# A change to a kernel

A Trainium2 kernel in raw Bass. Each change is traced through the code before it is run; then its result is given, and at the end why.

## The inputs

From the reference program:

~~~python
D_MODEL = 4096
BATCH = 1
SEQ = 256
DEPTH = 1
D_MIX = D_MODEL
MLSTM_WIDTH = D_MIX // 2
MLSTM_HEADS = 4
MLSTM_V_DIM = MLSTM_WIDTH // MLSTM_HEADS
MLSTM_QK_DIM = MLSTM_V_DIM // 2
MLSTM_QK_WIDTH = MLSTM_HEADS * MLSTM_QK_DIM
MLSTM_CHUNK = 64
CONV_WIDTH = 4
NSA_WIDTH = D_MIX - MLSTM_WIDTH
NSA_HEAD_DIM = 128
NSA_HEADS = NSA_WIDTH // NSA_HEAD_DIM
NSA_KV_GROUPS = 4
NSA_HPG = NSA_HEADS // NSA_KV_GROUPS
NSA_KV_WIDTH = NSA_KV_GROUPS * NSA_HEAD_DIM
CMP_BLOCK = 32
CMP_STRIDE = 16
SLC_BLOCK = 64
SLC_TOP_N = 16
WINDOW = 512
QUERY_BLOCK = 64
FORCE_BONUS = 1000.0
REL_BUCKETS = 32
REL_MAX_EXACT = REL_BUCKETS // 2
REL_MAX_DISTANCE = 1024
RMS_EPS = 1e-6
NEG_LOGIT = -1e30
SPLIT_SIZES = (
    MLSTM_QK_WIDTH, MLSTM_QK_WIDTH, MLSTM_WIDTH, MLSTM_WIDTH, MLSTM_WIDTH,
    MLSTM_HEADS, MLSTM_HEADS,
    NSA_WIDTH,
    NSA_KV_WIDTH, NSA_KV_WIDTH,
    NSA_KV_WIDTH, NSA_KV_WIDTH,
    NSA_KV_WIDTH, NSA_KV_WIDTH,
    3 * NSA_HEADS,
    NSA_WIDTH,
)
def setup_inputs(seed: int = 0) -> dict:
    key = jax.random.key(seed)
    ks = jax.random.split(key, 16)
    nrm = jax.random.normal
    f32 = jnp.float32
    return {
        "x": nrm(ks[0], (BATCH, SEQ, D_MODEL), f32),
        "norm_gain": 1.0 + 0.02 * nrm(ks[1], (D_MODEL,), f32),
        "w_in": nrm(ks[2], (D_MODEL, IN_COLS), f32) * D_MODEL ** -0.5,
        "w_conv": nrm(ks[3], (CONV_WIDTH, 2 * MLSTM_QK_WIDTH), f32) * CONV_WIDTH ** -0.5,
        "b_igate": 0.1 * nrm(ks[4], (MLSTM_HEADS,), f32),
        "b_fgate": 3.0 + 0.5 * nrm(ks[5], (MLSTM_HEADS,), f32),
        "mlstm_norm_gain": 1.0 + 0.02 * nrm(ks[6], (MLSTM_WIDTH,), f32),
        "cmp_k_pos": 0.1 * nrm(ks[7], (CMP_BLOCK, NSA_HEAD_DIM), f32),
        "cmp_k_w1": nrm(ks[8], (CMP_BLOCK, NSA_HEAD_DIM, NSA_HEAD_DIM), f32) * (CMP_BLOCK * NSA_HEAD_DIM) ** -0.5,
        "cmp_k_w2": nrm(ks[9], (NSA_HEAD_DIM, NSA_HEAD_DIM), f32) * NSA_HEAD_DIM ** -0.5,
        "cmp_v_pos": 0.1 * nrm(ks[10], (CMP_BLOCK, NSA_HEAD_DIM), f32),
        "cmp_v_w1": nrm(ks[11], (CMP_BLOCK, NSA_HEAD_DIM, NSA_HEAD_DIM), f32) * (CMP_BLOCK * NSA_HEAD_DIM) ** -0.5,
        "cmp_v_w2": nrm(ks[12], (NSA_HEAD_DIM, NSA_HEAD_DIM), f32) * NSA_HEAD_DIM ** -0.5,
        "rel_bias": 0.5 * nrm(ks[13], (REL_BUCKETS, NSA_HEADS), f32),
        "w_out": nrm(ks[14], (D_MIX, D_MODEL), f32) * D_MIX ** -0.5,
        "final_norm_gain": 1.0 + 0.02 * nrm(ks[15], (D_MODEL,), f32),
    }
def setup_inputs(seed=0):
    import zlib
    import numpy as np
    out = dict(_drawn_inputs(seed))
    spreads = {}
    factors = {'norm_gain': 3.787,
     'b_igate': 8.0,
     'mlstm_norm_gain': 7.184,
     'cmp_k_pos': 8.0,
     'cmp_k_w1': 2.716,
     'cmp_k_w2': 2.771,
     'cmp_v_pos': 5.289,
     'final_norm_gain': 2.826}
    for name, (base, spread) in spreads.items():
        noise = np.random.default_rng([zlib.crc32(name.encode()), seed]).standard_normal(out[name].shape)
        drawn = base * np.exp(spread * noise) if base else spread * noise
        out[name] = jnp.asarray(drawn.astype(out[name].dtype))
    for name, factor in factors.items():
        out[name] = (out[name] * factor).astype(out[name].dtype)
    return out
~~~

## The kernel

This version passes the check below. Parts that the changes do not touch are left out, as marked.

~~~python
import math
from contextlib import ExitStack
import numpy as np
import concourse.bass as bass
from concourse import mybir
F32 = mybir.dt.float32
F32R = mybir.dt.float32r
ALU = mybir.AluOpType
ACT = mybir.ActivationFunctionType
AX = mybir.AxisListType.X
P = 128
T = 256
TT = T // P
D = 4096
KT_IN = D // P
BW = 512
PAIRS = KT_IN // 2
RING = 4
LOADED = 32
LOOKAHEAD = 3
HEADS_M, QK_M, V_M = 4, 256, 512
GROUPS, HPG, DH = 4, 4, 128
HEADS_A = GROUPS * HPG
N_CMP, CMP_L, CMP_S = 15, 32, 16
BUCKETS = 32
EPS = 1e-6
NEG = -1e30
# ... lines 28 to 33 left out
N_IF, N_GATE = 2 * HEADS_M, 3 * HEADS_A
N_SMALL = N_IF + N_GATE
B_KV, B_Q0, B_NSA, B_MLSTM, B_OUT = 0, 6, 7, 15, 30
# ... lines 37 to 42 left out
def mixed_block():
    steps, extras = [], list(range(EXTRA))
    for c in range(PAIRS):
        if c % 2 == 1 or c >= 2 * SMALL_PAIRS:
            steps.append((extras.pop(0), None))
        steps.append((None, c))
# ... lines 49 to 65 stand in the diff
    def enter(self, i, per):
# ... lines 67 to 72 left out
        return v if self.i is None else self.i * self.per + v
# ... lines 74 to 80 stand in the diff
            return ctx.enter_context(nc.sbuf_tensor(name, [parts, cols], dt))
        def sem(name):
            return ctx.enter_context(nc.semaphore(name))
# ... lines 84 to 93 left out
        lhs_hi = sb("lhs_hi", KT_IN * T, F32R)[:, :].rearrange("p (k t) -> p k t", t=T)
# ... lines 95 to 104 left out
        lhs_lo = nc.alloc_sbuf_tensor_at("lhs_lo", [P, KT_IN * T], F32R, offset=lhs_lo_start)[
# ... lines 106 to 109 left out
        w_split = sb("w_split", 2 * RING * 2 * BW, F32R)[:, :].rearrange("p (s c) -> p s c", s=2)
        w_hi, w_lo = w_split[:, 0], w_split[:, 1]
# ... lines 112 to 124 stand in the diff
                for j, part in enumerate(("hi", "lo"))] for i, kind in enumerate("kv")]
# ... lines 126 to 129 left out
        Z = 32
        stage = at("stage", Z, TT * BW)[:, :].rearrange("p (a c) -> p a c", a=TT)
        ebuf = at("ebuf", Z + 4, TT * BW)[:, :].rearrange("p (a c) -> p a c", a=TT)
        gate_buf = at("gate_buf", Z + 8, TT * BW)[:, :].rearrange("p (a c) -> p a c", a=TT)
        toe = at("toe", Z + 12, HPG * T)
        v_split = at("v_split", Z + 16, 2 * 2 * TT * BW, F32R)[:, :].rearrange(
            "p (s j a c) -> p s j a c", s=2, j=2, a=TT)
        v_hi, v_lo = v_split[:, 0], v_split[:, 1]
# ... lines 138 to 149 stand in the diff
        conv_in = at("conv_in", Z + 16, 4 * PADT)[:, :].rearrange("p (c t) -> p c t", t=PADT)
# ... lines 151 to 168 left out
        hid_e = at("hid_e", Z + 40.5, 2 * 64)
# ... lines 170 to 180 stand in the diff
        w2, b_if = const["w2"], const["b_if"]
        bias_c = const["bias_c"].rearrange("p (a n h) -> p a n h", a=TT, h=HEADS_A)
# ... lines 183 to 201 left out
        acc = [[bank("acc_a0"), bank("acc_a1")], [bank("acc_b0"), bank("acc_b1")]]
# ... lines 203 to 208 stand in the diff
        half_in = sem("half_in")
# ... lines 210 to 212 left out
        consts_in = sem("consts_in")
# ... lines 214 to 223 left out
        pre_pe, pre_dve, pre_act, pre_pool = [sem(f"pre_{e}") for e in ("pe", "dve", "act", "pool")]
        ht_ready = sem("ht_ready")
        ht_hi = sem("ht_hi")
        ht_lo = sem("ht_lo")
# ... lines 228 to 238 left out
        pt_hi_done = sem("pt_hi_done")
        pt_lo_done = sem("pt_lo_done")
        o_ready = sem("o_ready")
        o_done = sem("o_done")
# ... lines 243 to 248 stand in the diff
        nm_done = sem("nm_done")
# ... lines 250 to 270 left out
        ym_done = sem("ym_done")
# ... lines 272 to 285 left out
        Y_COLS = D // 4
        LAST = (N_OUT - 1) * BW
        XC = 512
        T_CK, T_CV, T_SK, T_WK, T_AQ, T_MQK = 0, 1, 2, 3, 4, 8
# ... lines 290 to 295 left out
        def _(sp):
# ... lines 297 to 319 left out
            sp.dma_start(slot_of(0, 0, 1), w_all[0:P, 0:BW]).then_inc(half_in, 16)
# ... lines 321 to 331 left out
            fetch_xt(6)
# ... lines 333 to 338 stand in the diff
                fetch_x(i)
# ... lines 340 to 347 left out
            for t, done in enumerate((y0_done, y1_done)):
                for i in range(4):
                    cols = slice(i * Y_COLS, (i + 1) * Y_COLS)
                    sp.wait_ge(done, i + 1)
                    if (t, i) == (0, 3):
                        sp.wait_ge(y0_last, 1)
# ... lines 354 to 356 left out
        def _(pe):
            extra = 0
            def passes(dst, a, b, start, stop):
                pe.matmul(dst, a[0], b[0], start=start, stop=False)
                pe.matmul(dst, a[0], b[1], start=False, stop=False)
                return pe.matmul(dst, a[1], b[0], start=False, stop=stop)
            def two_products(dst, n, a, both, start, stop):
                pe.matmul(dst[:, 0:2 * n], a[0], both, start=start, stop=False)
                return pe.matmul(dst[:, 0:n], a[1], both[:, 0], start=False, stop=stop)
# ... lines 366 to 389 left out
            def transpose_stage(event, b):
                pe.wait_ge(acc0_free, b + 1)
                pe.wait_ge(acc1_free, b + 1)
                if not isinstance(event, int) or event > 0:
                    pe.wait_ge(tr_lo, event)
                for cc in range(4):
                    for t in range(TT):
                        o = (cc % 2) * T + t * P
                        last = pe.transpose((bv, bx)[cc // 2][:, o:o + P],
                                            stage[:, t, cc * P:(cc + 1) * P], ident)
                last.then_inc(tr_done, 1)
# ... lines 401 to 403 left out
            def early_pair(c):
# ... lines 405 to 427 left out
                pe.wait_ge(ht_hi, c)
# ... lines 429 to 431 left out
                pe.wait_ge(ht_lo, c + 1)
# ... lines 433 to 439 left out
                early_pair(c)
# ... lines 441 to 447 stand in the diff
                    for k in range(SMALL_K):
                        kk = i * SMALL_K + k
                        col = (q % RING) * 2 * BW + k * N_SMALL
# ... lines 451 to 455 left out
            def compressor_pair(q, j, i):
                for m in range(CMP_PL):
                    at_ = i * CMP_PL + m
                    cols = slice((q % RING) * 2 * BW, (q % RING + 1) * 2 * BW)
# ... lines 460 to 542 left out
            stream(5, 1, {1: [window_key_block]})
# ... lines 544 to 554 stand in the diff
                            for m in (k_hi, k_lo)]
                    passes(halves(bx)[:, :, 0:n], q, keys, True, True)
# ... lines 557 to 590 stand in the diff
                for n in range(2):
                    stream(b + n, 1 - n, {s - n * PAIRS: f for s, f in pieces.items()
                                          if n * PAIRS <= s < (n + 1) * PAIRS})
            with pe.Fori(0, GROUPS - 1) as g:
                group(g)
            group(GROUPS - 1)
            def spread_m():
                pe.wait_ge(m_spread, 1)
                for i in range(HEADS_M * TT):
                    last = pe.matmul((by, bz)[i // 4][:, (i % 4) * P:(i % 4 + 1) * P],
# ... lines 601 to 630 left out
            def head(h, blocks, last={}):
                pieces = head_pieces(h)
# ... lines 633 to 661 stand in the diff
                pair(B_OUT + 1, c, 1, ((acc0_free, B_OUT), (acc1_free, B_OUT)))
# ... lines 663 to 681 left out
        def _(act):
            chain = Count()
            extra = 0
            def link(ins):
                chain.n += 1
                ins.then_inc(act_chain, 1)
                act.wait_ge(act_chain, chain.value())
# ... lines 689 to 712 left out
            def transposed(event, dst):
                act.wait_ge(tr_done, event + 1)
                act.activation(dst(0), tiles(bv[:, :]), ACT.Copy)
                act.activation(dst(1), tiles(bx[:, :]), ACT.Copy).then_inc(tr_hi, 1)
            def staged_values(b, dst):
                act.wait_ge(acc1_free, b + 1)
                act.wait_ge(acc0_free, b + 1)
                act.activation(dst, stage[:, :, :], ACT.Copy).then_inc(v_split_hi, 1)
            act.wait_ge(warm_set, 1)
            act.activation(spare[:, 1:2], warm[:, 0:1].bitcast(F32), ACT.Copy)
            def first_hi(c):
# ... lines 724 to 726 left out
                for kk in (2 * c, 2 * c + 1):
                    last = act.activation(lhs_hi[:, kk, :], x_t[:, kk, :], ACT.Copy,
# ... lines 729 to 736 stand in the diff
                                          ACT.Copy, scale=gain_mix[:, kk:kk + 1])
                last.then_inc(ht_hi, 1)
            act.wait_ge(half_in, 16)
            act.activation(w_hi[:, 0:BW], w_raw[:, 0:BW], ACT.Copy).then_inc(half_hi, 1)
            act.wait_ge(w_loaded[0], LOADED)
            act.activation(w_hi[:, BW:2 * BW], w_raw[:, BW:2 * BW], ACT.Copy).then_inc(hi_done, 1)
# ... lines 743 to 746 left out
            for c in range(PAIRS):
# ... lines 748 to 750 left out
                if c >= PAIRS - 8:
                    i, t = divmod(c - (PAIRS - 8), 2)
                    act.wait_ge(x_in[2 * i], 16)
# ... lines 754 to 760 stand in the diff
            act.dma_start(toe[:, :], toe_bias[:, 0:HPG * T]).then_inc(toe_in, 16)
            def positions_hi():
                act.activation(cin[0][0][:, GROUPS * T:], pos_t[:, 0:CMP_L], ACT.Copy)
                act.activation(cin[1][0][:, GROUPS * T:], pos_t[:, CMP_L:2 * CMP_L], ACT.Copy
                               ).then_inc(pre_act, 1)
# ... lines 766 to 769 left out
            def small_exponentials():
                act.wait_ge(pre_dve, 4)
                act.activation(g_sig[:, :, :], small[:, :, N_IF:], ACT.Exp, scale=-1.0
                               ).then_inc(pre_act, 1)
                link(act.activation(log_f[:, :, :], f_abs[:, :, :], ACT.Exp, scale=-1.0))
                act.activation(log_f[:, :, :], log_f[:, :, :], ACT.Ln, bias=1.0
                               ).then_inc(pre_act, 1)
            def hidden_exponentials():
                act.wait_ge(pre_dve, 5)
                act.activation(hid_e[:, :], hid[:, :], ACT.Exp, scale=-1.0).then_inc(pre_act, 1)
# ... lines 780 to 786 stand in the diff
                               ).then_inc(pre_act, 1)
# ... lines 788 to 807 left out
            act.wait_ge(v_split_lo, 2)
# ... lines 809 to 815 stand in the diff
                        act.activation(halves(lg)[:, b, 0:n], halves(lg)[:, b, 0:n], ACT.Exp,
                                       bias=nmax[:, 1 + b:2 + b], accum_out=rsum[:, 1 + b:2 + b])
# ... lines 818 to 828 stand in the diff
                def gate_exp():
                    act.wait_ge(acc1_free, 2 * g + (B_NSA + 1))
                    act.wait_ge(acc0_free, 2 * g + (B_NSA + 1))
                    act.activation(ebuf[:, :, :], gate_buf[:, :, :], ACT.Exp, scale=-1.0
                                   ).then_inc(az_e, 1)
                def next_bias():
                    act.wait_ge(l_done, g * UNITS + UNITS)
                    act.dma_start(toe[:, :], toe_bias[:, bass.ds((g + 1) * HPG * T, HPG * T)]
                                  ).then_inc(toe_in, 16)
                entries = [(2, lambda: transposed(g + T_AQ, lambda i: q_hi[:, 2 * i:2 * i + 2, :])),
                           (16, take_gate), (17, gate_exp)]
                for u in range(UNITS):
# ... lines 841 to 846 stand in the diff
            def group(g, last=False):
                b, pieces = 2 * g + B_NSA, group_pieces(g, last)
                for n in range(2):
                    stream(b + n, {s - n * PAIRS: f for s, f in pieces.items()
                                   if n * PAIRS <= s < (n + 1) * PAIRS}, first=True)
                act.wait_ge(tr_done, g + (T_AQ + 1))
                take(b + 1, 0, stage[:, 0, :])
# ... lines 854 to 902 left out
            def head(h, blocks, last={}):
                b, pieces = 4 * h + B_MLSTM, head_pieces(h)
                pieces[3] = {1: [lambda: silu_gate(h)]}
                for c, late in last.items():
                    pieces[2].setdefault(c, []).extend(late)
                stage_free = ((tr_done, h + (T_MQK + 1)), (v_split_lo, h + 3), None,
                              (mz_done, h + 1))
                for n in range(blocks):
                    stream(b + n, pieces.get(n))
                    if stage_free[n] is not None:
                        act.wait_ge(*stage_free[n])
                    take(b + n, 1 - n % 2, stage[:, 0, :])
# ... lines 915 to 964 left out
        def _(dve):
            chain = Count()
            extra = 0
            def link(ins):
                chain.n += 1
                ins.then_inc(dve_chain, 1)
                dve.wait_ge(dve_chain, chain.value())
# ... lines 972 to 1006 left out
            def sigmoid(ready, buf, done, slots):
                flat_buf = flat(buf)
                def piece(i):
                    if i == 0:
                        dve.wait_ge(*ready)
                        link(dve.tensor_scalar(flat_buf, flat_buf, 1.0, None, ALU.add))
                    part = flat_buf[:, i * 256:(i + 1) * 256]
                    last = dve.reciprocal(part, part)
                    if i == 3:
                        last.then_inc(done, 1)
                return [(n, lambda i=i: piece(i)) for i, n in enumerate(slots)]
# ... lines 1018 to 1023 left out
            def first_lo(c):
                if c == 0:
                    dve.wait_ge(first_x_hi, 1)
                else:
                    dve.wait_ge(ht_hi, c)
                for kk in (2 * c, 2 * c + 1):
                    last = dve.scalar_tensor_tensor(
                        lhs_lo[:, kk, :], x_t[:, kk, :], gain_t[:, kk:kk + 1],
                        lhs_hi[:, kk, :].bitcast(F32), ALU.mult, ALU.subtract)
# ... lines 1033 to 1038 stand in the diff
                        lhs_lo[:, kk, :], (by, bz)[c % 2][:, k * T:(k + 1) * T],
                        gain_mix[:, kk:kk + 1], lhs_hi[:, kk, :].bitcast(F32), ALU.mult,
                        ALU.subtract)
                last.then_inc(ht_lo, 1)
# ... lines 1043 to 1049 left out
            dve.tensor_tensor(w_lo[:, 0:BW], w_raw[:, 0:BW], w_hi[:, 0:BW].bitcast(F32),
                              ALU.subtract).then_inc(half_lo, 1)
            dve.wait_ge(hi_done, 1)
            dve.tensor_tensor(w_lo[:, BW:2 * BW], w_raw[:, BW:2 * BW],
                              w_hi[:, BW:2 * BW].bitcast(F32), ALU.subtract).then_inc(lo_done, 1)
# ... lines 1055 to 1058 left out
            for c in range(PAIRS):
# ... lines 1060 to 1066 stand in the diff
            take(0, 0, stage[:, 1, :])
            def positions_lo():
                dve.wait_ge(pre_act, 2)
# ... lines 1070 to 1100 left out
            def hidden():
# ... lines 1102 to 1115 left out
                for j in range(2):
                    last = dve.tensor_scalar(hid[:, j * 64:(j + 1) * 64],
                                             hid[:, j * 64:(j + 1) * 64], hid_b[:, j:j + 1], None,
# ... lines 1119 to 1124 stand in the diff
                dve.scalar_tensor_tensor(log_f[:, :, :], small[:, :, HEADS_M:N_IF], 0.0,
# ... lines 1126 to 1129 left out
            def decay_columns():
                dve.wait_ge(pre_pe, 3)
                link(dve.tensor_copy(f_cum[:, :, :], bx[:, 0:8].rearrange("p (a h) -> p a h", a=TT)))
                dve.tensor_tensor(a_col[:, :, :], small[:, :, 0:HEADS_M], f_cum[:, :, :],
                                  ALU.subtract).then_inc(pre_dve, 1)
# ... lines 1135 to 1142 stand in the diff
                dve.tensor_tensor_scan(m_row[:, :], a_row[:, :], a_row[:, :], 0.0, ALU.max,
# ... lines 1144 to 1170 left out
            dve.wait_ge(v_split_lo, 2)
# ... lines 1172 to 1178 stand in the diff
                        dve.wait_ge(toe_in, g * 16 + 16)
                    dve.wait_ge(s_ready, g * UNITS + u + 1)
# ... lines 1181 to 1189 left out
                    link(dve.scalar_tensor_tensor(lg_c, by[:, NP16:NP16 + N_CMP], DH ** -0.5, lg_c,
                                                  ALU.mult, ALU.add))
# ... lines 1192 to 1205 stand in the diff
                    link(dve.reciprocal(coef[:, :], rsum[:, :]))
                    link(dve.tensor_tensor(coef[:, :], coef[:, :], flat(g_sig)[
                        :, bass.ds(3 * (g * HPG + hh) + t * N_GATE, 3)], ALU.mult))
                    for b in range(2):
                        dve.tensor_scalar(halves(lg)[:, b, 0:n], halves(lg)[:, b, 0:n],
                                          coef[:, 1 + b:2 + b], None, ALU.mult)
                    dve.scalar_tensor_tensor(lg[:, 512:512 + N_CMP], lg[:, 512:512 + N_CMP],
# ... lines 1213 to 1234 stand in the diff
            def group(g):
                b, pieces = 2 * g + B_NSA, group_pieces(g)
                for n in range(2):
                    stream(b + n, {s - n * PAIRS: f for s, f in pieces.items()
                                   if n * PAIRS <= s < (n + 1) * PAIRS}, first=True)
                dve.wait_ge(tr_done, g + (T_AQ + 1))
                take(b + 1, 0, stage[:, 1, :])
# ... lines 1242 to 1244 left out
            chain.leave(GROUPS - 1)
# ... lines 1246 to 1251 stand in the diff
                for i, bk in enumerate((by, bz)):
# ... lines 1253 to 1332 left out
            def head(h, blocks, last={}):
                b, pieces = 4 * h + B_MLSTM, head_pieces(h)
                for c, late in last.items():
                    pieces[2].setdefault(c, []).extend(late)
                pieces[3] = piece_map(*silu_gate(h), (8, lambda: head_output(h)))
                stage_free = ((tr_done, h + (T_MQK + 1)), (v_split_lo, h + 3), (mo_e, h + 1),
                              (mz_done, h + 1))
                for n in range(blocks):
                    stream(b + n, pieces.get(n))
                    dve.wait_ge(*stage_free[n])
                    take(b + n, 1 - n % 2, stage[:, 1, :])
# ... lines 1344 to 1398 left out
        def _(pool):
            chain = Count()
            def link(ins):
                chain.n += 1
                ins.then_inc(pool_chain, 1)
                pool.wait_ge(pool_chain, chain.value())
# ... lines 1405 to 1408 left out
            rsqrt_mean(rstd[:, :], ss[:, :], D, m_half[:, :]).then_inc(pre_pool, 1)
            pool.memset(gate_buf[:, 0, 0:1], 0.0).then_inc(az_free, 1)
# ... lines 1411 to 1413 left out
            def group(g):
# ... lines 1415 to 1424 stand in the diff
            def head(h):
                pool.wait_ge(conv_r, h + 1)
                pool.tensor_tensor(qk[:, :, :], qk[:, :, :], qk_sig, ALU.mult
                                   ).then_inc(qk_done, 1)
                pool.wait_ge(ssm_done, h + 1)
                link(pool.tensor_tensor(hr[:, :], ssm[:, :], eps_m[:, :], ALU.add))
                link(pool.tensor_tensor(hr[:, :], hr[:, :], inv_m[:, :], ALU.mult))
                pool.tensor_tensor(hr[:, :], hr[:, :], m_half[:, :], ALU.pow).then_inc(hr_done, 1)
                pool.wait_ge(mz_r, h + 1)
                pool.tensor_tensor(gate_buf[:, :, :], stage[:, :, :], ebuf[:, :, :], ALU.mult
                                   ).then_inc(mz_done, 1)
# ... lines 1436 to 1441 left out
            with pool.Fori(0, N_OUT - 1) as n:
                pool.wait_ge(sq_done, n + 1)
                for t in range(TT):
                    dst = res[:, t, bass.ds(n * BW, BW)]
                    last = pool.tensor_tensor(dst, dst, gain_f[:, bass.ds(n * BW, BW)], ALU.mult)
                last.then_inc(gained, 1)
            for t in range(TT):
# ... lines 1449 to 1455 stand in the diff
    exact = BUCKETS // 2
# ... lines 1457 to 1460 left out
def constants(mlstm_norm_gain, cmp_k_pos, cmp_v_pos, w_conv, cmp_k_w2, cmp_v_w2, b_igate, b_fgate,
              rel_bias):
    s, t = np.arange(P)[:, None], np.arange(P)[None, :]
    tri = (s <= t).astype(np.float32)
# ... lines 1465 to 1468 left out
    bias_c = np.where((dist >= 0)[:, :, None], rel_bias[buckets(dist)], np.float32(NEG))
    found = dict(
        ident=np.eye(P, dtype=np.float32), tri=tri,
        diag_mask=np.where(tri > 0, np.float32(0), np.float32(NEG)),
        cmp_01=by_token((dist >= 0).astype(np.float32)),
        gain_mix=np.concatenate([np.ones((P, KT_IN // 2), np.float32),
                                 mlstm_norm_gain.reshape(KT_IN // 2, P).T], axis=1),
        pos=np.concatenate([cmp_k_pos.T, cmp_v_pos.T], axis=1),
        conv=w_conv.reshape(4, 16, P).transpose(2, 1, 0).reshape(P, 64),
# ... lines 1478 to 1485 stand in the diff
    return toe.transpose(0, 2, 1).reshape(P, HEADS_A * T).astype(np.float32)
def weight_stream(w_in, w_out, cmp_k_w1, cmp_v_w1):
    def block(w, col, order=range(PAIRS)):
# ... lines 1489 to 1492 left out
    def extra(i):
        found = np.zeros((P, 2 * BW), w_in.dtype)
# ... lines 1495 to 1514 left out
        for col in (C_MV, C_MO, C_MZ):
# ... lines 1516 to 1519 left out
def kernel(x, norm_gain, w_in, w_conv, b_igate, b_fgate, mlstm_norm_gain,
# ... lines 1521 to 1524 left out
    (x, norm_gain, w_conv, b_igate, b_fgate, mlstm_norm_gain, cmp_k_pos, cmp_v_pos, cmp_k_w2,
# ... lines 1526 to 1538 stand in the diff
    for name, a in arrays.items():
        a = np.ascontiguousarray(a)
        feed[f"in_{name}"] = a
        args.append(nc.dram_tensor(f"in_{name}", a.shape, mybir.dt.from_np(a.dtype),
# ... lines 1543 to 1547 left out
~~~

## The check

Each version is built for the chip and then run in the instruction-level simulator with its race detector on. The run must end, and the outputs must be finite and agree with the reference within bounds. A version can fail by a data race, a semaphore race, a deadlock, NaN or inf, wrong values, a read of memory that it has not written, or a refusal by the build. The simulator fills memory that was never written with NaN and refuses most reads of bytes that still belong to an earlier tile.

## Change 1, to the kernel above

~~~diff
--- before.py
+++ after.py
@@ -49,17 +49,25 @@
     assert not extras
     return [(MIXED * PAIRS + j, *step) for j, step in enumerate(steps)]
 UNIT0, UNIT_STEP, UNITS = 3, 3, HPG * TT
+GATE_T = 30
 TOE = 383
 NP16 = 16
 CHUNKS = T // CMP_S
 CIN = GROUPS * T + CMP_L
 ROWS = CIN // CMP_S
 MIX_EARLY, MIX_LATE = PAIRS - 2, 11
+MIX_M = PAIRS // 2
 WARM = 8
 XT_CHUNKS = ((0, 2), (2, 4), (4, 6), (6, 8), (8, 12), (12, 16), (16, 24), (24, 32))
-CONST_COLS = (("ident", P), ("tri", P), ("diag_mask", P), ("cmp_01", TT * N_CMP),
-              ("gain_mix", KT_IN), ("pos", 2 * CMP_L), ("conv", 16 * 4), ("w2", 2 * P),
-              ("b_if", N_IF), ("bias_c", TT * N_CMP * HEADS_A))
+EARLY_COLS = (("tri", P), ("pos", 2 * CMP_L), ("w2", 2 * P), ("b_if", N_IF))
+CONST_COLS = (("ident", P), ("diag_mask", P), ("cmp_01", TT * N_CMP), ("gain_mix", KT_IN),
+              ("conv", 16 * 4), ("bias_c", TT * N_CMP * HEADS_A))
+UNIT_ORDER = [(hh, 1) for hh in range(HPG)] + [(hh, 0) for hh in range(HPG)]
+BATCHES = ((1, (0, 1), 1), (1, (2, 3), 3), (0, (0, 1, 2, 3), 7))
+STACK = 32
+STACKED = 2 * STACK + N_CMP
+def batch_of(u):
+    return next(j for j, (_, _, last) in enumerate(BATCHES) if u <= last)
 class Count:
     def __init__(self):
         self.base, self.n, self.i, self.per = 0, 0, None, 0
@@ -74,7 +82,7 @@
 def flat(ap):
     return ap.rearrange("p a b -> p (a b)")
 def hybrid_layer(nc, x, x_cols_first, w_all, final_norm_gain,
-                 consts, toe_bias, out):
+                 consts, early_consts, toe_bias, out):
     ctx = ExitStack()
     with ctx:
         def sb(name, cols, dt=F32, parts=P):
@@ -112,13 +120,13 @@
         w_raw = sb("w_raw", RING * 2 * BW)
         KIB = 1024
         arena_start = (nc.sbuf_base + 31) // 32 * 32
-        sb("arena", (32 * KIB + 55552) // 4)
+        sb("arena", (32 + 56) * KIB // 4 + KIB // 16)
         def at(name, kib, cols, dt=F32, parts=P):
             return nc.alloc_sbuf_tensor_at(name, [parts, cols], dt,
                                            offset=arena_start + int(kib * KIB))
         wide = at("wide", 0, TT * D)
         x_nat = wide[:, :].rearrange("p (a d) -> p a d", a=TT)
-        mix_a = wide[:, 0:D].rearrange("p (a c) -> p a c", a=TT)
+        mix_t = wide[:, 0:D].rearrange("p (k t) -> p k t", t=T)
         mix_m = wide[:, D:2 * D].rearrange("p (a c) -> p a c", a=TT)
         res = x_nat
         cin = [[at(f"cmp_{kind}_{part}", (2 * i + j) * 5.5, CIN, F32R)[:, :]
@@ -138,12 +146,9 @@
         q_hi, q_lo = [at(n, Z + 32 + 4 * i, HPG * T, F32R)[:, :].rearrange(
             "p (h t) -> p h t", t=T) for i, n in enumerate(("q_hi", "q_lo"))]
         lgs = [at(f"lg{i}", Z + 40 + 2.0625 * i, 512 + NP16) for i in range(2)]
-        pt_hi, pt_lo = [at(n, Z + 44.25 + 2 * i, 512, F32R) for i, n in enumerate(("pt_hi", "pt_lo"))]
-        pct_hi, pct_lo = [at(n, Z + 48.25 + 0.5 * i, P, F32R)
-                          for i, n in enumerate(("pct_hi", "pct_lo"))]
-        vc_split = at("vc_split", Z + 49.25, 2 * GROUPS * P, F32R)[:, :].rearrange(
-            "p (s c) -> p s c", s=2)
-        vc_hi, vc_lo = vc_split[:, 0], vc_split[:, 1]
+        vc = at("vc", Z + 44.25, GROUPS * P, F32R)
+        pct = at("pct", Z + 46.25, HPG * P, F32R)
+        pt_hi, pt_lo = [at(n, Z + 48.25 + 4 * i, 1024, F32R) for i, n in enumerate(("pt_hi", "pt_lo"))]
         hm = at("hm", Z + 12, TT * BW)[:, :].rearrange("p (a c) -> p a c", a=TT)
         m_wide = at("m_wide", Z + 12, 8 * P)[:, :].rearrange("p (i m) -> p i m", m=P)
         PADT = T + 3
@@ -170,11 +175,13 @@
         a_row = at("a_row", Z + 41, T, parts=4)
         m_row = at("m_row", Z + 42, T, parts=4)
         c128 = sb("c128", consts.shape[1])
+        c_early = at("c_early", Z + 16, early_consts.shape[1])
         const = {}
-        o = 0
-        for name, n in CONST_COLS:
-            const[name] = c128[:, o:o + n]
-            o += n
+        for tile, columns in ((c128, CONST_COLS), (c_early, EARLY_COLS)):
+            o = 0
+            for name, n in columns:
+                const[name] = tile[:, o:o + n]
+                o += n
         ident, tri, diag_mask = const["ident"], const["tri"], const["diag_mask"]
         cmp_01 = const["cmp_01"].rearrange("p (a n) -> p a n", a=TT)
         gain_mix, pos_t, conv_w = const["gain_mix"], const["pos"], const["conv"]
@@ -203,6 +210,15 @@
         bx, by, bz, bv = bank("bank_x"), bank("bank_y"), bank("bank_z"), bank("bank_v")
         def halves(t):
             return t[:, 0:512].rearrange("p (b s) -> p b s", b=2)
+        def transposed_tiles(u):
+            _, t = UNIT_ORDER[u]
+            if t:
+                return bz[:, :].rearrange("p (q c) -> p q c", c=P)
+            return halves(bz)[:, :, 0:P]
+        def in_batch(m, u):
+            hh, _ = UNIT_ORDER[u]
+            heads = BATCHES[batch_of(u)][1]
+            return m[:, :].rearrange("p (q h c) -> p q h c", h=len(heads), c=P)[:, :, hh - heads[0], :]
         x_in = [sem(f"x_in{i}") for i in range(8)]
         xt_in = [sem(f"xt_in{i}") for i in range(len(XT_CHUNKS))]
         first_x_hi = sem("first_x_hi")
@@ -243,6 +259,8 @@
         az_e = sem("az_e")
         az_r = sem("az_r")
         az_mul = sem("az_mul")
+        gt_ready = sem("gt_ready")
+        gt_done = sem("gt_done")
         az_free = sem("az_free")
         m_spread = sem("m_spread")
         nm_ready = sem("nm_ready")
@@ -333,6 +351,7 @@
             fetch_first(5, 6)
             fetch_xt(7)
             fetch_first(7)
+            sp.dma_start(c_early[:, :], early_consts).then_inc(consts_in, 16)
             sp.dma_start(c128[:, :], consts).then_inc(consts_in, 16)
             for i in range(8):
                 fetch_first(8 + i)
@@ -441,7 +460,7 @@
             for c in range(LOOKAHEAD, PAIRS):
                 pe.wait_ge(ht_lo, c + 1)
                 pair(0, c, 0)
-            pe.wait_ge(consts_in, 16)
+            pe.wait_ge(consts_in, 32)
             stream(1, 1, {6: [lambda: transpose_stage(T_CK, 0)]})
             def small_pair(q, i):
                 for t in range(TT):
@@ -544,11 +563,13 @@
             stream(B_Q0, 0)
             def group_pieces(g):
                 def logits(u):
-                    hh, t = divmod(u, TT)
+                    hh, t = UNIT_ORDER[u]
                     n = P * (t + 1)
                     q = [m[:, hh, t * P:(t + 1) * P] for m in (q_hi, q_lo)]
                     if u == 0:
                         pe.wait_ge(tr_lo, g + (T_AQ + 1))
+                        if not isinstance(g, int) or g > 0:
+                            pe.wait_ge(gt_done, g)
                     else:
                         pe.wait_ge(l_done, g * UNITS + u)
                     keys = [m.rearrange("p j g t -> p j (g t)")[:, :, bass.ds(g * T, n)]
@@ -557,34 +578,46 @@
                     two_products(by[:, :], NP16, q, kc_split[:, :, bass.ds(g * NP16, NP16)],
                                  True, True).then_inc(s_ready, 1)
                 def weights_t(u):
-                    t = u % TT
+                    _, t = UNIT_ORDER[u]
                     lg = lgs[u % 2]
                     pe.wait_ge(p_done, g * UNITS + u + 1)
+                    if u:
+                        pe.wait_ge(pt_lo_done, g * UNITS + u)
                     for b in range(2):
                         for s in range(t + 1):
                             pe.transpose(bz[:, (2 * b + s) * P:(2 * b + s + 1) * P],
                                          halves(lg)[:, b, s * P:(s + 1) * P], ident)
-                    if u:
-                        pe.wait_ge(o_done, g * UNITS + u)
-                    pe.transpose(bv[0:N_CMP, 2 * P:3 * P], lg[:, 512:512 + N_CMP],
+                    pe.transpose(by[0:N_CMP, P:2 * P], lg[:, 512:512 + N_CMP],
                                  ident).then_inc(pt_ready, 1)
-                def values(u):
-                    t = u % TT
-                    pe.wait_ge(pt_lo_done, g * UNITS + u + 1)
-                    for b in range(2):
-                        for s in range(t + 1):
-                            cols = slice((2 * b + s) * P, (2 * b + s + 1) * P)
-                            two_products(bv[:, :], P, (pt_hi[:, cols], pt_lo[:, cols]),
-                                         v_split[:, :, b, s, bass.ds(g * P, P)],
-                                         b == 0 and s == 0, False)
-                    two_products(bv[:, :], P, (pct_hi[0:N_CMP, :], pct_lo[0:N_CMP, :]),
-                                 vc_split[0:N_CMP, :, bass.ds(g * P, P)],
-                                 False, True).then_inc(o_ready, 1)
+                def values(j):
+                    t, heads, last_unit = BATCHES[j]
+                    n = len(heads) * P
+                    pe.wait_ge(pt_lo_done, g * UNITS + last_unit + 1)
+                    if j:
+                        pe.wait_ge(o_done, g * len(BATCHES) + j)
+                    tiles = [(b, s) for b in range(2) for s in range(t + 1)]
+                    for i, (b, s) in enumerate(tiles):
+                        passes(bv[:, 0:n], [m[:, b, s, bass.ds(g * P, P)] for m in (v_hi, v_lo)],
+                               [m[:, i * n:(i + 1) * n] for m in (pt_hi, pt_lo)], i == 0, False)
+                    pe.matmul(bv[:, 0:n], vc[0:STACKED, bass.ds(g * P, P)],
+                              pct[0:STACKED, heads[0] * P:heads[0] * P + n], start=False,
+                              stop=True).then_inc(o_ready, 1)
+                def gate_t():
+                    pe.wait_ge(az_mul, g + 1)
+                    pe.wait_ge(pt_lo_done, g * UNITS + UNITS)
+                    for hh in range(HPG):
+                        for t in range(TT):
+                            o = (hh % 2) * T + t * P
+                            last = pe.transpose((bz, by)[hh // 2][:, o:o + P],
+                                                gate_buf[:, t, hh * P:(hh + 1) * P], ident)
+                    last.then_inc(gt_ready, 1)
                 entries = [(1, lambda: transpose_stage(g + T_AQ, 2 * g + B_Q0))]
                 for u in range(UNITS):
-                    s = UNIT0 + UNIT_STEP * u
-                    entries += [(s + 3, lambda u=u: weights_t(u)), (s + 4, lambda u=u: values(u))]
+                    entries.append((UNIT0 + UNIT_STEP * u + 3, lambda u=u: weights_t(u)))
+                for j, (_, _, u) in enumerate(BATCHES):
+                    entries.append((UNIT0 + UNIT_STEP * u + 4, lambda j=j: values(j)))
                 entries += [(UNIT0 + UNIT_STEP * u, lambda u=u: logits(u)) for u in range(UNITS)]
+                entries.append((GATE_T, gate_t))
                 return piece_map(*entries)
             def group(g):
                 b, pieces = 2 * g + B_NSA, group_pieces(g)
@@ -633,29 +666,25 @@
                 pieces[2] = last
                 for n in range(blocks):
                     stream(4 * h + B_MLSTM + n, 1 - n % 2, pieces.get(n))
-            def mix_t(c):
-                if c == 0:
+            def mix_columns(c):
+                if c == MIX_M:
                     pe.wait_ge(hm_done, HEADS_M)
-                if c < PAIRS // 2:
-                    src, col = mix_a, c * 2 * P
-                    pe.wait_ge(az_free, GROUPS + 1)
                 else:
-                    src, col = mix_m, (c - PAIRS // 2) * 2 * P
-                    pe.wait_ge(ym_done, (c - PAIRS // 2) // 2 + 1)
-                if c >= 2:
                     pe.wait_ge(ht_lo, PAIRS + c - 1)
+                col = (c - MIX_M) * 2 * P
+                pe.wait_ge(ym_done, (c - MIX_M) // 2 + 1)
                 for k in range(2):
                     for t in range(TT):
                         last = pe.transpose((by, bz)[c % 2][:, k * T + t * P:k * T + (t + 1) * P],
-                                            src[:, t, col + k * P:col + (k + 1) * P], ident)
+                                            mix_m[:, t, col + k * P:col + (k + 1) * P], ident)
                 last.then_inc(ht_ready, 1)
             spread_m()
             with pe.Fori(0, HEADS_M - 1) as h:
                 head(h, 4)
-            head(HEADS_M - 1, 3, {c + 2: [lambda c=c: mix_t(c)] for c in range(MIX_EARLY)})
+            head(HEADS_M - 1, 3, {c + 2: [lambda c=c: mix_columns(c)] for c in range(MIX_M, MIX_EARLY)})
             for c in range(PAIRS):
                 if MIX_LATE <= c < MIX_LATE + PAIRS - MIX_EARLY:
-                    mix_t(MIX_EARLY + c - MIX_LATE)
+                    mix_columns(MIX_EARLY + c - MIX_LATE)
                 pe.wait_ge(ht_lo, PAIRS + c + 1)
                 pair(B_OUT, c, 0, ((acc0_free, B_OUT - 1), (acc1_free, B_OUT - 1)))
             for c in range(PAIRS):
@@ -729,8 +758,13 @@
                                           scale=gain_t[:, kk:kk + 1])
                 last.then_inc(ht_hi, 1)
             def mix_hi(c):
-                act.wait_ge(ht_ready, c + 1)
                 act.wait_ge(pe_used, (B_OUT - 1) * PAIRS + (EXTRA + 1) + c)
+                if c < MIX_M:
+                    act.wait_ge(az_free, GROUPS + 1)
+                    act.activation(lhs_hi[:, 2 * c:2 * c + 2, :], mix_t[:, 2 * c:2 * c + 2, :],
+                                   ACT.Copy).then_inc(ht_hi, 1)
+                    return
+                act.wait_ge(ht_ready, c - MIX_M + 1)
                 for k in range(2):
                     kk = 2 * c + k
                     last = act.activation(lhs_hi[:, kk, :], (by, bz)[c % 2][:, k * T:(k + 1) * T],
@@ -754,7 +788,7 @@
                     act.wait_ge(x_in[2 * i + 1], 16)
                     link(act.activation(junk[:, :], x_nat[:, t, i * 1024:(i + 1) * 1024],
                                         ACT.Square, accum_out=ss8[:, t, i:i + 1]))
-            act.wait_ge(consts_in, 16)
+            act.wait_ge(consts_in, 32)
             act.activation(spare[:, 2:3], gain_t[:, 0:1], ACT.Copy).then_inc(pre_act, 1)
             act.wait_ge(pre_pool, 1)
             take(0, 0, stage[:, 0, :])
@@ -780,7 +814,8 @@
             def compressed_hi():
                 act.wait_ge(pre_pe, 2)
                 act.activation(kc_hi[:, :], by[:, 0:GROUPS * NP16], ACT.Copy)
-                act.activation(vc_hi[0:N_CMP, :], bz[0:N_CMP, :], ACT.Copy).then_inc(pre_act, 1)
+                act.activation(vc[STACK:STACK + N_CMP, :], bz[0:N_CMP, :], ACT.Copy)
+                act.activation(vc[0:N_CMP, :], bz[0:N_CMP, :], ACT.Copy).then_inc(pre_act, 1)
             def e_neg_m_exp():
                 act.wait_ge(pre_dve, 10)
                 act.activation(e_neg_m[:, :, :], e_neg_m[:, :, :], ACT.Exp, scale=-1.0
@@ -809,7 +844,7 @@
             take(B_Q0, 0, stage[:, 0, :])
             def group_pieces(g, last):
                 def exponentials(u):
-                    n = P * (u % TT + 1)
+                    n = P * (UNIT_ORDER[u][1] + 1)
                     lg = lgs[u % 2]
                     act.wait_ge(l_done, g * UNITS + u + 1)
                     for b in range(2):
@@ -818,11 +853,29 @@
                     act.activation(lg[:, 512:512 + N_CMP], lg[:, 512:512 + N_CMP], ACT.Exp,
                                    bias=nmax[:, 0:1], accum_out=rsum[:, 0:1]).then_inc(e_done, 1)
                 def weights_hi(u):
-                    n = P * (u % TT + 1)
+                    hh, _ = UNIT_ORDER[u]
+                    j = batch_of(u)
                     act.wait_ge(pt_ready, g * UNITS + u + 1)
-                    act.activation(halves(pt_hi)[:, :, 0:n], halves(bz)[:, :, 0:n], ACT.Copy)
-                    act.activation(pct_hi[0:N_CMP, :], bv[0:N_CMP, 2 * P:3 * P],
-                                   ACT.Copy).then_inc(pt_hi_done, 1)
+                    if j:
+                        act.wait_ge(o_ready, g * len(BATCHES) + j)
+                    act.activation(in_batch(pt_hi, u), transposed_tiles(u), ACT.Copy)
+                    for o in (2 * STACK, 0):
+                        last = act.activation(pct[o:o + N_CMP, hh * P:(hh + 1) * P],
+                                              by[0:N_CMP, P:2 * P], ACT.Copy)
+                    last.then_inc(pt_hi_done, 1)
+                def outputs(j):
+                    t, heads, _ = BATCHES[j]
+                    n = len(heads)
+                    act.wait_ge(o_ready, g * len(BATCHES) + j + 1)
+                    act.activation(mix_t[:, bass.ds(g * HPG + heads[0], n), t * P:(t + 1) * P],
+                                   bv[:, 0:n * P].rearrange("p (h t) -> p h t", t=P),
+                                   ACT.Copy).then_inc(o_done, 1)
+                def gate_columns():
+                    act.wait_ge(gt_ready, g + 1)
+                    by_tile = ebuf[:, :, :].rearrange("p a c -> p (a c)")
+                    for i, bk in enumerate((bz, by)):
+                        last = act.activation(by_tile[:, i * 512:(i + 1) * 512], bk[:, :], ACT.Copy)
+                    last.then_inc(gt_done, 1)
                 def take_gate():
                     act.wait_ge(az_free, g + 1)
                     take(2 * g + B_NSA, 1, gate_buf[:, 0, :])
@@ -841,6 +894,9 @@
                     s = UNIT0 + UNIT_STEP * u
                     entries += [(s + 1, lambda u=u: exponentials(u)),
                                 (s + 3, lambda u=u: weights_hi(u))]
+                for j, (_, _, u) in enumerate(BATCHES):
+                    entries.append((UNIT0 + UNIT_STEP * u + 5, lambda j=j: outputs(j)))
+                entries.append((GATE_T + 1, gate_columns))
                 if not last:
                     entries.append((28, next_bias))
                 return piece_map(*entries)
@@ -1033,6 +1089,12 @@
                 last.then_inc(ht_lo, 1)
             def mix_lo(c):
                 dve.wait_ge(ht_hi, PAIRS + c)
+                if c < MIX_M:
+                    pair = slice(2 * c, 2 * c + 2)
+                    dve.tensor_tensor(lhs_lo[:, pair, :], mix_t[:, pair, :],
+                                      lhs_hi[:, pair, :].bitcast(F32), ALU.subtract
+                                      ).then_inc(ht_lo, 1)
+                    return
                 for k in range(2):
                     kk = 2 * c + k
                     last = dve.scalar_tensor_tensor(
@@ -1060,7 +1122,7 @@
                 if c + 3 < PAIRS:
                     first_lo(c + 3)
                 slot(0, c)
-            dve.wait_ge(consts_in, 16)
+            dve.wait_ge(consts_in, 32)
             dve.wait_ge(pre_act, 1)
             dve.tensor_reduce(ss[:, :], ss8[:, :, :], AX, ALU.add).then_inc(pre_dve, 1)
             dve.wait_ge(pre_pool, 1)
@@ -1119,6 +1181,8 @@
                                              ALU.add)
                 last.then_inc(pre_dve, 1)
             def sigmoids():
+                for m in (vc, pct):
+                    link(dve.memset(m[0:STACKED, :].bitcast(F32), 0.0))
                 dve.wait_ge(pre_act, 5)
                 link(dve.tensor_scalar(hid_e[:, :], hid_e[:, :], 1.0, None, ALU.add))
                 dve.reciprocal(hid_e[:, :], hid_e[:, :]).then_inc(pre_dve, 1)
@@ -1135,8 +1199,8 @@
                 dve.wait_ge(pre_act, 6)
                 dve.tensor_tensor(kc_lo[:, :], by[:, 0:GROUPS * NP16], kc_hi[:, :].bitcast(F32),
                                   ALU.subtract)
-                link(dve.tensor_tensor(vc_lo[0:N_CMP, :], bz[0:N_CMP, :],
-                                       vc_hi[0:N_CMP, :].bitcast(F32), ALU.subtract))
+                link(dve.tensor_tensor(vc[2 * STACK:STACKED, :], bz[0:N_CMP, :],
+                                       vc[0:N_CMP, :].bitcast(F32), ALU.subtract))
             def running_maximum():
                 dve.wait_ge(pre_pe, 4)
                 link(dve.tensor_copy(a_row[:, :], bx[0:4, 128:128 + T]))
@@ -1172,7 +1236,7 @@
             take(B_Q0, 0, stage[:, 1, :])
             def group_pieces(g):
                 def logits(u):
-                    hh, t = divmod(u, TT)
+                    hh, t = UNIT_ORDER[u]
                     n = P * (t + 1)
                     lg = lgs[u % 2]
                     if u == 0:
@@ -1192,14 +1256,8 @@
                     dve.tensor_reduce(nmax[:, 1:3], halves(lg)[:, :, 0:n], AX, ALU.max, negate=True)
                     dve.tensor_reduce(nmax[:, 0:1], lg[:, 512:512 + N_CMP], AX, ALU.max,
                                       negate=True).then_inc(l_done, 1)
-                def outputs(u):
-                    hh, t = divmod(u, TT)
-                    dve.wait_ge(o_ready, g * UNITS + u + 1)
-                    out_ = mix_a[:, t, bass.ds(g * BW + hh * P, P)]
-                    link(dve.tensor_copy(out_, bv[:, 0:P]))
-                    dve.tensor_tensor(out_, out_, bv[:, P:2 * P], ALU.add).then_inc(o_done, 1)
                 def weights(u):
-                    hh, t = divmod(u, TT)
+                    hh, t = UNIT_ORDER[u]
                     n = P * (t + 1)
                     lg = lgs[u % 2]
                     dve.wait_ge(e_done, g * UNITS + u + 1)
@@ -1213,22 +1271,23 @@
                                              coef[:, 0:1], cmp_01[:, t, :], ALU.mult, ALU.mult
                                              ).then_inc(p_done, 1)
                 def weights_lo(u):
-                    n = P * (u % TT + 1)
+                    hh, _ = UNIT_ORDER[u]
+                    cols = slice(hh * P, (hh + 1) * P)
                     dve.wait_ge(pt_hi_done, g * UNITS + u + 1)
-                    dve.tensor_tensor(halves(pt_lo)[:, :, 0:n], halves(bz)[:, :, 0:n],
-                                      halves(pt_hi)[:, :, 0:n].bitcast(F32), ALU.subtract)
-                    dve.tensor_tensor(pct_lo[0:N_CMP, :], bv[0:N_CMP, 2 * P:3 * P],
-                                      pct_hi[0:N_CMP, :].bitcast(F32), ALU.subtract
+                    dve.tensor_tensor(in_batch(pt_lo, u), transposed_tiles(u),
+                                      in_batch(pt_hi, u).bitcast(F32), ALU.subtract)
+                    dve.tensor_tensor(pct[STACK:STACK + N_CMP, cols], by[0:N_CMP, P:2 * P],
+                                      pct[0:N_CMP, cols].bitcast(F32), ALU.subtract
                                       ).then_inc(pt_lo_done, 1)
                 def take_gate():
                     dve.wait_ge(az_free, g + 1)
                     take(2 * g + B_NSA, 1, gate_buf[:, 1, :])
                 entries = [(2, lambda: transposed(g + T_AQ, *two((q_hi, q_lo), lambda m: m))),
                            (16, take_gate)]
-                gate = sigmoid((az_e, g + 1), ebuf, az_r, (19, 22, 25, 28))
+                gate = sigmoid((az_e, g + 1), ebuf, az_r, (18, 20, 22, 24))
                 for u in range(UNITS):
                     s = UNIT0 + UNIT_STEP * u
-                    entries += [(s + 5, lambda u=u: outputs(u)), (s + 2, lambda u=u: weights(u)),
+                    entries += [(s + 2, lambda u=u: weights(u)),
                                 (s + 3, lambda u=u: weights_lo(u))]
                 entries += [(UNIT0 + UNIT_STEP * u, lambda u=u: logits(u)) for u in range(UNITS)]
                 return piece_map(*entries, *gate)
@@ -1246,6 +1305,7 @@
             group(GROUPS - 1)
             dve.tensor_copy(m_wide, flat(m_neg).unsqueeze(2)
                             .broadcast_to([P, HEADS_M * TT, P])).then_inc(m_spread, 1)
+            dve.wait_ge(o_ready, GROUPS * len(BATCHES))
             link(dve.memset(conv_in[:, :, 0:3], 0.0))
             def stabilisers():
                 dve.wait_ge(nm_ready, 1)
@@ -1415,10 +1475,11 @@
                 pool.wait_ge(az_r, g + 1)
                 pool.tensor_tensor(gate_buf[:, :, :], gate_buf[:, :, :], ebuf[:, :, :], ALU.mult
                                    ).then_inc(az_mul, 1)
-                pool.wait_ge(az_mul, g + 1)
-                pool.wait_ge(o_done, g * UNITS + UNITS)
-                dst = mix_a[:, :, bass.ds(g * BW, BW)]
-                pool.tensor_tensor(dst, dst, gate_buf[:, :, :], ALU.mult).then_inc(az_free, 1)
+                pool.wait_ge(gt_done, g + 1)
+                pool.wait_ge(o_done, (g + 1) * len(BATCHES))
+                dst = mix_t[:, bass.ds(g * HPG, HPG), :]
+                pool.tensor_tensor(dst, dst, ebuf[:, :, :].rearrange("p a c -> p (a c)").rearrange(
+                    "p (h t) -> p h t", t=T), ALU.mult).then_inc(az_free, 1)
             with pool.Fori(0, GROUPS - 1) as g:
                 group(g)
             group(GROUPS - 1)
@@ -1449,7 +1510,7 @@
                 pool.wait_ge(ssf_sum, t + 1)
                 rsqrt_mean(fr[:, t:t + 1], ss[:, t:t + 1], D, m_half[:, t:t + 1]
                            ).then_inc(fr_done, 1)
-GROUP_LINKS = 5 * UNITS + 1
+GROUP_LINKS = 4 * UNITS + 1
 HEAD_LINKS = 1 + 3 + 1 + 4 + 1 + 1
 def buckets(dist):
     n = np.maximum(dist, 0)
@@ -1478,8 +1539,9 @@
         w2=np.concatenate([cmp_k_w2, cmp_v_w2], axis=1),
         b_if=np.broadcast_to(np.concatenate([b_igate, b_fgate]), (P, N_IF)),
         bias_c=by_token(bias_c))
-    assert all(found[name].shape == (P, n) for name, n in CONST_COLS)
-    return np.concatenate([found[name] for name, _ in CONST_COLS], axis=1).astype(np.float32)
+    assert all(found[name].shape == (P, n) for name, n in CONST_COLS + EARLY_COLS)
+    return [np.concatenate([found[name] for name, _ in columns], axis=1).astype(np.float32)
+            for columns in (CONST_COLS, EARLY_COLS)]
 def key_bias(rel_bias):
     dist = T - P + np.arange(P)[:, None] - np.arange(T)[None, :]
     toe = np.where((dist >= 0)[:, :, None], rel_bias[buckets(dist)], np.float32(NEG))
@@ -1526,13 +1588,14 @@
      cmp_v_w2, rel_bias) = map(np.asarray, (
          x, norm_gain, w_conv, b_igate, b_fgate, mlstm_norm_gain, cmp_k_pos, cmp_v_pos, cmp_k_w2,
          cmp_v_w2, rel_bias))
+    kept, early = constants(mlstm_norm_gain, cmp_k_pos, cmp_v_pos, w_conv, cmp_k_w2, cmp_v_w2,
+                            b_igate, b_fgate, rel_bias)
     arrays = dict(
         x=x, x_cols_first=np.concatenate(
             [norm_gain.reshape(KT_IN, P).T,
              x[0].T.reshape(KT_IN, P, T).transpose(1, 0, 2).reshape(P, KT_IN * T)], axis=1),
         w_all=weight_stream(*map(np.asarray, (w_in, w_out, cmp_k_w1, cmp_v_w1))), final_norm_gain=final_norm_gain,
-        consts=constants(mlstm_norm_gain, cmp_k_pos, cmp_v_pos, w_conv, cmp_k_w2, cmp_v_w2,
-                         b_igate, b_fgate, rel_bias),
+        consts=kept, early_consts=early,
         toe_bias=key_bias(rel_bias))
     nc = bacc.Bacc("TRN2", target_bir_lowering=False, num_devices=1)
     feed, args = {}, []
~~~

### Trace

1. The hunks, in order.
   - Constants: `GATE_T`, `MIX_M`, `EARLY_COLS`, `UNIT_ORDER`, `BATCHES`, `STACK`, `STACKED` = 79.
   - Arena resized; `mix_a` becomes `mix_t`; `vc`, `pct`, `pt_hi`, `pt_lo` are laid out anew; `c_early` at Z+16.
   - Views `transposed_tiles`, `in_batch`; semaphores `gt_ready`, `gt_done`; a second DMA on `consts_in`.
   - PE: new unit order, compressed transpose moved from `bv` to `by`, batched transposed `values`, `gate_t`, `mix_columns`.
   - ACT: `mix_hi`, `compressed_hi`, `weights_hi`, `outputs`, `gate_columns`.
   - DVE: `mix_lo`, memsets of `vc`/`pct`, `vc` lo rows, `outputs` removed, `weights_lo`, sigmoid slots, an `o_ready` wait.
   - Pool: final multiply on `mix_t` with `ebuf`. `GROUP_LINKS` 5 to 4; host arrays split.

2. Space. Arena: 88*1024 + 256 = 90368 B; before 32768 + 55552 = 88320 B, so +2048. `c128` loses 128+64+256+8 = 456 columns, 1824 B. Net growth is 224 B; the total cannot be formed. Offsets from Z: lgs end at 44.125 KiB, `vc` 44.25 to 46.25, `pct` to 48.25, `pt_hi` to 52.25, `pt_lo` to 56.25, which is the arena's end. They do not overlap.

3. `c_early` occupies Z+16 to about Z+17.8, under `v_hi`. Are `tri`, `w2`, `b_if` read before `staged_values` overwrites them? The uses of `tri` and the placement of the pre-pieces are left out, so nothing is decided here. The load: both DMAs add 16 to `consts_in`, and PE, ACT and DVE wait for 32, the full sum, so mixed completions cannot satisfy the wait early.

4. Stacked compressed product. `vc` rows 0 and 32 hold hi, 64 holds lo; `pct` rows 0 and 64 hold hi, 32 holds lo. The sum is hi*hi + hi*lo + lo*hi. Gap rows 15..31 and 47..63 are zeroed by the memsets over 0:79, linked before the `hid_e` reciprocal that leads to PE's compressed product, so before ACT's `vc` write. Starts 0, 32, 64 are quadrant starts. Values are right.

5. Batched layout. Batch 0: t=1, heads 0,1, n=256, tiles i=0..3, reads `i*n` up to 1024; `in_batch` gives q=4, h=2. Batch 2: t=0, four heads, n=512, q=2. Both agree. The output is [dim, query], written to `mix_t[:, g*4+head, t*128:]`, matching the (k t) layout of `lhs_hi`. The gain for those k is ones, so the plain copy in `mix_hi` is right.

6. Reuse of `pt_*`. `weights_hi(2)` waits `o_ready` 3g+1, from `values(0)` at slot 10, itself at slot 12. `weights_hi(4)` waits 3g+2, from slot 16, itself at slot 18. `weights_hi(0)` of the next group follows ACT's own `outputs(2)`, which waited 3g+3. Closed. `bv`: `values(j)` waits `o_done` 3g+j, and for j=0 the acc-free waits of `transpose_stage` and `tr_lo` cover the earlier readers.

7. `bz`: `weights_t(u)` waits `pt_lo_done` g*8+u, after both readers of unit u-1. `gate_t` waits for all 8. Closed.

8. During the units `by` now has two tenants: compressed logits in columns 0..31 and the transposed compressed weights in 128..255. Take u=0, g=0. PE slot 6 runs `weights_t(0)`, ending in `pe.transpose(by[0:N_CMP, P:2 * P], ...).then_inc(pt_ready, 1)`. The entries list places `logits` after the transposes, and u=1 sits at slot 3+3=6 as well, so in list order `logits(1)` comes next on PE. The body of `piece_map` is left out; `logits` is appended last of the unit pieces in both the PE and DVE lists, which reads as list order.

9. What does `logits(1)` wait for before writing `by`? Only `pe.wait_ge(l_done, g * UNITS + u)`, i.e. l_done >= 1. That was met before `exponentials(0)`, hence before p_done and the transposes. PE therefore goes on with three passes into `bx`, then `two_products(by[:, :], NP16, ...)` over all 128 partitions.

10. Meanwhile ACT `weights_hi(0)` passes `pt_ready` 1, copies 512 columns of `bz`, and then reads `by[0:N_CMP, P:2 * P]` twice. DVE `weights_lo(0)` reads the same columns after `pt_hi_done`. Does anything order PE's write of `by` after these reads? `pt_lo_done` is waited on only by `weights_t(1)` at slot 9 and `values(0)` at slot 10; `gt_done` is for u=0. Nothing does. The bytes differ, but the bank and quadrant 0 are the same, and the Trainium skill's PSUM page makes a TensorE write beside another engine's read of one bank and quadrant a collision, whichever columns are touched.

11. Was that pair separate earlier? The removed line put the transpose in `bv[0:N_CMP, 2 * P:3 * P]`, with `o_done` before it and `values` behind `pt_lo_done`; `logits(u+1)` touched only `bx` and `by`. So the overlap is new. A middle trip repeats it: u=4 at slot 18, `logits(5)` waits l_done g*8+5, already met; u=6 at slot 24 likewise with `logits(7)`. After u=7 no logits follow. If `piece_map` instead ran `logits` first, DVE's order of `weights_lo(u)` before `logits(u+1)` would still leave PE's transpose beside nothing, so the finding depends on list order.

12. Gate path. DVE sigmoid ends at slot 24, Pool raises `az_mul`, PE slot 30 transposes `gate_buf`, ACT slot 31 writes `ebuf` after `gt_ready`, Pool reads after `gt_done`; the next `take_gate` waits `az_free` g+1. No cycle. `spread_m` rewrites `by`/`bz` after `m_spread`; DVE's last slot of the group needs the hi split of ACT's last slot, which follows `gate_columns` if `first=True` puts pieces ahead of the slot (body left out).

13. Links per unit: the removed `outputs` had one, 5 to 4, plus one sigmoid link, matching `GROUP_LINKS`. The `conv_in` memset over `v_split` waits `o_ready` 12 = 4*3. `mix_columns(8)` waits `hm_done`; c=10 waits `ht_lo` 25, which is `mix_lo(8)`. `mix_hi(8)` waits `ht_ready` 1. Counts agree.

14. Weighing. Arithmetic, counts and layout hold. The one open access is PE's `two_products(by, ...)` of unit u+1 beside ACT's and DVE's reads of `by` for unit u, met first in group 0 at slot 6 and recurring for seven units a group. The forecast is a PSUM bank conflict; the unseen `piece_map` order and early-constant lifetime leave some doubt.

Verdict before the run: it fails with a data race (chance of passing: 32 in 100).

### Result

The version was refused by the build.

~~~text
AssertionError: a register-held lhsT / LDWEIGHTS address is not supported with float32r operands
  line 407, in stream: piece()
  line 618, in <lambda>: entries.append((UNIT0 + UNIT_STEP * u + 4, lambda j=j: values(j)))
  line 600, in values: passes(bv[:, 0:n], [m[:, b, s, bass.ds(g * P, P)] for m in (v_hi, v_lo)],
  line 379, in passes: pe.matmul(dst, a[0], b[0], start=start, stop=False)
~~~

## Trying a fix

The build refuses an lhsT whose address sits in a register when the operands are float32r. Change 1 made the values stationary: line 600 hands `passes` the slices `bass.ds(g * P, P)` of `v_hi` and `v_lo` as `a`, and line 379 uses `a[0]` as lhsT. In `pe.Fori`, `g` is a register; before, only the moving side carried it. The matmul on `vc[0:STACKED, bass.ds(g * P, P)]` has the same slip. PE needs compile-time `g`; unrolling its group loop cures both and keeps the transposed layout, while every count stays the same. `group(GROUPS - 1)` already runs with an integer. The patch also orders what step 10 found: `logits(u)` may write `by` beside reads of the previous unit's transpose, so it now waits for `pt_lo_done`.

~~~diff
--- before.py
+++ after.py
@@ -573,4 +573,5 @@
                     else:
                         pe.wait_ge(l_done, g * UNITS + u)
+                        pe.wait_ge(pt_lo_done, g * UNITS + u)
                     keys = [m.rearrange("p j g t -> p j (g t)")[:, :, bass.ds(g * T, n)]
                             for m in (k_hi, k_lo)]
@@ -625,7 +626,6 @@
                     stream(b + n, 1 - n, {s - n * PAIRS: f for s, f in pieces.items()
                                           if n * PAIRS <= s < (n + 1) * PAIRS})
-            with pe.Fori(0, GROUPS - 1) as g:
+            for g in range(GROUPS):
                 group(g)
-            group(GROUPS - 1)
             def spread_m():
                 pe.wait_ge(m_spread, 1)
~~~

All lhsT addresses in the PE groups become constants, and each group keeps its waits and increments. The added wait is met by `weights_lo(u - 1)`, which precedes `logits(u)` in DVE's list, after `weights_t(u - 1)` on PE; another order inside `piece_map` could deadlock. Space is unchanged by the patch, but the lifetime of `c_early` under `v_hi` remains unproved. A pass is more likely than not. Chance of passing: 73 in 100.

The patched version passed the check.

The patched version passes the check; it was not run on a chip. The integer `g` cures the refusal at both `values` operands. The added `pt_lo_done` wait orders the `by` accesses of step 10, which no run tested alone; whether the check needs it is unknown. It gives up any overlap of `logits(u)` with the previous unit's reads, and the loop its rolled form. The order inside `piece_map` was a guess at left-out lines.

## Why change 1 failed

The builder refuses a float32r matmul whose lhsT starts at a register-held address; the rule comes from its message. Before the change, `values` used static slices of `pt_hi` and `pt_lo` as the stationary operand, and only the moving operands, slices of `v_split` and `vc_split`, depended on `g`. Transposing the output swapped the two roles. An integer `g` removes the refused form rather than silencing the check.

On a chip. The build refuses this version, so no program exists and nothing reaches a chip.

The trace in hindsight. Step 5 is where the fault was missed. What it states holds: it checked tile counts and the output layout of `values`, but never asked which operand had become stationary or whether its address was static. Step 4 did the same with `vc`: it checked partition starts 0, 32 and 64, but not `bass.ds(g * P, P)` in lhsT. The `keys` in `logits` still carry their `bass.ds` in the moving operand, while `q` is static. The printed `pe.Fori` showed that `g` was a register. That contrast was the cue; the refusal itself is known only from the builder.

Steps 8 to 11 named a `by` conflict between PE's logits and the ACT and DVE reads. No run shows it: the build stopped first, and the patched version adds a wait that orders those accesses. The last sentence of step 11 reverses PE's order but keeps DVE's, although both lists go through `piece_map`, so it does not show that the conflict depends on list order. Step 14 was false in calling this `by` write the one open access, since the register-held lhsT was open too, and the verdict's data race is not the recorded failure, which is a refusal by the build.

To carry over. When a change gives a float32r matmul a new lhsT, as swapping its operands does, check whether the address of that lhsT is held in a register, as a slice by a hardware loop's register makes it. The message shows that this builder refuses it, although the same register-held slice was accepted as the moving operand.
